# A change to a kernel

A Trainium2 kernel in raw Bass. Each change is traced through the code before it is run; then its result is given, and at the end why.

## The inputs

From the reference program:

~~~python
D_MODEL = 1024
BATCH = 1
SEQ = 1024
DEPTH = 1
D_MIX = D_MODEL
HEAD_DIM = 64
N_ATT_HEADS = 8
D_ATT = N_ATT_HEADS * HEAD_DIM
N_GM_GROUPS = 8
GM_GROUP_DIM = 64
D_GM = N_GM_GROUPS * GM_GROUP_DIM
BLOCK = 128
CHUNK = 128
D_IN = 3 * D_ATT + N_ATT_HEADS + 2 * D_GM
D_FF = ((8 * D_MODEL // 3 + 255) // 256) * 256
PLE_DIM = 256
EPS = 1e-6
NEG_INF = -1e30
kernel_name = "hybrid_fox_gmlp_sandwich_ple"
_drawn_inputs = setup_inputs
def setup_inputs(seed: int = 0) -> dict:
    key = jax.random.key(seed)
    ks = jax.random.split(key, 20)
    L = DEPTH
    f32 = jnp.float32
    def nrm(k, shape, scale):
        return jax.random.normal(k, shape, f32) * scale
    def gain(k, shape):
        return 1.0 + 0.05 * jax.random.normal(k, shape, f32)
    return {
        "x": jax.random.normal(ks[0], (BATCH, SEQ, D_MODEL), f32),
        "p": jax.random.normal(ks[1], (DEPTH, BATCH, SEQ, PLE_DIM), f32),
        "mix_pre_norm": gain(ks[2], (L, D_MODEL)),
        "mix_post_norm": gain(ks[3], (L, D_MODEL)),
        "w_in": nrm(ks[4], (L, D_MODEL, D_IN), D_MODEL ** -0.5),
        "b_forget": jax.random.uniform(ks[5], (L, N_ATT_HEADS), f32, 2.0, 6.0),
        "gm_v_norm": gain(ks[6], (L, D_GM)),
        "gm_w_s": nrm(ks[7], (L, N_GM_GROUPS, CHUNK, CHUNK), 0.5 * CHUNK ** -0.5),
        "gm_b_s": 1.0 + 0.05 * jax.random.normal(ks[8], (L, N_GM_GROUPS, CHUNK), f32),
        "mix_out_norm": gain(ks[9], (L, D_MIX)),
        "w_out": nrm(ks[10], (L, D_MIX, D_MODEL), D_MIX ** -0.5),
        "ffn_pre_norm": gain(ks[11], (L, D_MODEL)),
        "ffn_post_norm": gain(ks[12], (L, D_MODEL)),
        "w_ffn_in": nrm(ks[13], (L, D_MODEL, 2 * D_FF), D_MODEL ** -0.5),
        "w_ffn_out": nrm(ks[14], (L, D_FF, D_MODEL), D_FF ** -0.5),
        "w_ple": nrm(ks[15], (L, PLE_DIM, D_MODEL), PLE_DIM ** -0.5),
        "ple_norm": gain(ks[16], (L, D_MODEL)),
        "w_ple_gate": nrm(ks[17], (L, D_MODEL, D_MODEL), D_MODEL ** -0.5),
    }
def setup_inputs(seed=0):
    import zlib
    import numpy as np
    out = dict(_drawn_inputs(seed))
    spreads = {}
    factors = {'gm_v_norm': 19.009, 'ple_norm': 3.853, 'gm_b_s': 5.955, 'ffn_post_norm': 2.842}
    for name, (base, spread) in spreads.items():
        noise = np.random.default_rng([zlib.crc32(name.encode()), seed]).standard_normal(out[name].shape)
        drawn = base * np.exp(spread * noise) if base else spread * noise
        out[name] = __import__('jax').numpy.asarray(drawn.astype(out[name].dtype))
    for name, factor in factors.items():
        out[name] = (out[name] * factor).astype(out[name].dtype)
    return out
~~~

## The kernel

This version passes the check below. Parts that the changes do not touch are left out, as marked.

~~~python
import concourse.bass as bass
import numpy as np
from concourse import mybir
TOKENS, D_MODEL = 1024, 1024
HEADS, HEAD_DIM = 8, 64
D_ATT = HEADS * HEAD_DIM
GROUPS, GROUP_DIM, CHUNK = 8, 64, 128
D_GM = GROUPS * GROUP_DIM
D_FF = ((8 * D_MODEL // 3 + 255) // 256) * 256
PLE_DIM = 256
EPS = 1e-6
P = 128
TT = TOKENS // P
KT = D_MODEL // P
FT = D_FF // P
PAIRS = HEADS // 2
BANK = 512
UNIT = 1024
NT_COLS = D_MODEL // P
U_GATING, U_QK, U_MIX = 0, 12, 20
U_FFN = U_MIX + 8
U_PLE = U_FFN + 3 * FT
U_GATE = U_PLE + 2
UNITS = U_GATE + 8
RAW_SLOTS, WEIGHT_SLOTS = 2, 4
class Steps:
    def __init__(self, engine, semaphore):
        self.engine, self.semaphore, self.done, self.turn = engine, semaphore, 0, 0
    def __call__(self, instruction):
        instruction.then_inc(self.semaphore, 1)
        self.done += 1
        self.engine.wait_ge(self.semaphore, self.turn + self.done)
    def loop(self, i, per):
        self.start, self.per, self.turn = self.done, per, i * per
    def end_loop(self, turns):
        assert self.done - self.start == self.per
        self.done, self.turn = self.start + turns * self.per, 0
def build_trunk(nc, x, weights, w_forget, b_forget, p_t, ws_t, b_s, gains, gm_gain, c_scratch, out):
    fp32, fp32r, bf16 = mybir.dt.float32, mybir.dt.float32r, mybir.dt.bfloat16
    ALU, ACT, AX = mybir.AluOpType, mybir.ActivationFunctionType, mybir.AxisListType
    KB = 1024
# ... lines 42 to 44 left out
    def place(name, shape, dtype, region, kb=0.0):
        return nc.alloc_sbuf_tensor_at(name, [P, *shape], dtype, offset=at[region] + int(kb * KB))
# ... lines 47 to 54 left out
    v_raw = place("v_raw", [TT, D_ATT], fp32, "f", 32)
    vn = place("vn", [2, TT, D_GM], fp32r, "f", 48)
    qk_raw = place("qk_raw", [PAIRS, 2, TOKENS], fp32, "f", 48)
# ... lines 58 to 62 left out
    q2 = [place(f"q2_{a}", [TOKENS], fp32r, "hn", 32 + 4 * a) for a in range(2)]
    k2 = [place(f"k2_{a}", [2, TOKENS], fp32r, "hn", 40 + 8 * a) for a in range(2)]
    v2 = place("v2", [TT, 2, 2, HEAD_DIM], fp32r, "hn", 56)
# ... lines 66 to 97 left out
    ps = nc.alloc_psum_tensor("ps", [P, 8, BANK], fp32)
    def sem(name):
        return nc.alloc_semaphore(name)
    raw_in = [sem(f"raw_in{s}") for s in range(RAW_SLOTS)]
    high_made, w_ready, w_used = sem("high_made"), sem("w_ready"), sem("w_used")
# ... lines 103 to 115 left out
    qk_done, qk_out, f_done, f_logit, f_exp, f_ln, c_ready, c_out = (
        sem("qk_done"), sem("qk_out"), sem("f_done"), sem("f_logit"), sem("f_exp"), sem("f_ln"),
        sem("c_ready"), sem("c_out"))
    bias_in = [sem(f"bias_in{a}") for a in range(2)]
    heads_high, heads_ready = sem("heads_high"), sem("heads_ready")
    scores_done, scored, exped, p_moved, p_high, p_split = (
        sem("scores_done"), sem("scored"), sem("exped"), sem("p_moved"), sem("p_high"), sem("p_split"))
    pv_done, out_t_made, folded, attended = sem("pv_done"), sem("out_t_made"), sem("folded"), sem("attended")
# ... lines 124 to 130 left out
    gate_done, gate_out, pt_high, pt_ready = sem("gate_done"), sem("gate_out"), sem("pt_high"), sem("pt_ready")
    ple_done, e_out, e_squared, e_rooted, e_scaled, row_ready, stored = (
        sem("ple_done"), sem("e_out"), sem("e_squared"), sem("e_rooted"), sem("e_scaled"),
        sem("row_ready"), sem("stored"))
    G_PRE, G_MIX, G_POST, G_FFN, G_FFN_POST, G_PLE = range(6)
    SQRT_ALL, SQRT_HALF = 1.0 / D_MODEL, 1.0 / D_ATT
    TILES = [(a, q) for a in range(2) for q in range(TT)]
    PARTS = [q // 4 + 1 for _, q in TILES]
    PART_AT = [sum(PARTS[:j]) for j in range(len(TILES) + 1)]
    BLOCKS = len(TILES) // 2
    N_TILES, N_PARTS = len(TILES), PART_AT[-1]
    DEPTH = 5
    SPLIT_AT = {0: (1, 0), 1: (1, 1), 2: (1, 2), 4: (1, 3), 8: (0, 0), 9: (0, 1), 10: (0, 2), 11: (0, 3)}
    SPLITS = 4
    def lagged(turn, j, lag):
        if j >= lag:
            return (turn, j - lag) if j - lag < N_TILES else None
        return None if is_first(turn) else (turn - 1, j - lag + N_TILES)
    def is_first(turn):
        return isinstance(turn, int) and turn == 0
    def pairs_of_heads(engine, body):
        body(0, N_TILES)
        with engine.Fori(1, PAIRS - 1) as i:
            body(i, N_TILES)
        body(PAIRS - 1, N_TILES + DEPTH)
    def chunk_full(engine, done, chunk, first_unit, t):
        if t < TT - 1:
            engine.wait_ge(done, (TT - 1) * chunk + t + 1)
        else:
            engine.wait_ge(w_used, first_unit + 4 * chunk + 4)
    def tile_full(engine, done, tiles, unit, half):
        if half == 0:
            engine.wait_ge(done, tiles + 1)
        else:
            engine.wait_ge(w_used, unit + 1)
    block = nc.Block()
    with block:
        @block.sync
        def _(sp):
            for s in range(RAW_SLOTS):
                sp.dma_start(w_raw[:, s, :], weights[s]).then_inc(raw_in[s], 16)
            with sp.Fori(1, UNITS // RAW_SLOTS) as i:
                for s in range(RAW_SLOTS):
                    sp.wait_ge(w_ready, RAW_SLOTS * i + (s + 1 - RAW_SLOTS))
                    sp.dma_start(w_raw[:, s, :], weights[bass.ds(RAW_SLOTS * i + s, 1)][0]
                                 ).then_inc(raw_in[s], 16)
# ... lines 177 to 182 left out
        def _(pool):
            pool.memset(ident[:, :], 0.0).then_inc(consts_made, 1)
            pool.memset(ident_bf[:, :], 0.0).then_inc(consts_made, 1)
            pool.memset(causal_bf[:, :], 0.0).then_inc(consts_made, 1)
            pool.memset(fold[:, :], 0.0).then_inc(consts_made, 1)
            pool.memset(eps[:, :], EPS).then_inc(consts_made, 1)
            pool.wait_ge(consts_made, 5)
            for m in (ident, ident_bf):
                pool.affine_select(out=m[:, :], in_=m[:, :], compare_op=ALU.not_equal, fill=1.0, base=0,
# ... lines 192 to 194 left out
            for half in range(2):
                pool.wait_ge(consts_made, 8 + half)
                pool.affine_select(out=fold[:, :], in_=fold[:, :], compare_op=ALU.not_equal, fill=1.0,
                                   base=-HEAD_DIM * half, pattern=[[-1, HEAD_DIM]],
                                   channel_multiplier=1).then_inc(consts_made, 1)
            def split(u, s, raw_turn):
                raw, parts = w_raw[:, s % RAW_SLOTS, :], w_split[s % WEIGHT_SLOTS]
                pool.wait_ge(raw_in[s % RAW_SLOTS], raw_turn)
                pool.sem_inc(pool_passed, 1)
                pool.tensor_scalar(parts[:, 0, :], raw, 1.0, 1.0, ALU.mult, ALU.mult).then_inc(high_made, 1)
                pool.wait_ge(high_made, u + 1)
                pool.tensor_tensor(parts[:, 1, :], raw, parts[:, 0, :].bitcast(fp32),
                                   ALU.subtract).then_inc(w_ready, 1)
            def residual(t, posted, ready):
                pool.wait_ge(posted, t + 1)
                pool.tensor_tensor(h[:, t, :], h[:, t, :], y[:, t, :], ALU.add).then_inc(ready, 1)
            def split_in_turn(u):
                pool.wait_ge(w_used, u + 1 - WEIGHT_SLOTS)
                split(u, u % WEIGHT_SLOTS, 16 * (u // RAW_SLOTS + 1))
            def split_units(first, last):
                with pool.Fori(first // WEIGHT_SLOTS, last // WEIGHT_SLOTS) as i:
                    for s in range(WEIGHT_SLOTS):
                        pool.wait_ge(w_used, WEIGHT_SLOTS * i + (s + 1 - WEIGHT_SLOTS))
                        split(WEIGHT_SLOTS * i + s, s, 32 * i + 16 * (s // RAW_SLOTS + 1))
            for s in range(WEIGHT_SLOTS):
                split(s, s, 16 * (s // RAW_SLOTS + 1))
            pool.wait_ge(ws_in, 16)
            pool.affine_select(out=ws_raw[:, :, :], in_=ws_raw[:, :, :], compare_op=ALU.is_ge,
                               fill=0.0, base=0, pattern=[[0, GROUPS], [1, CHUNK]],
                               channel_multiplier=-1).then_inc(ws_masked, 1)
            pool.wait_ge(ws_masked, 1)
            pool.tensor_scalar(ws_split[:, 0, :, :], ws_raw[:, :, :], 1.0, 1.0, ALU.mult,
                               ALU.mult).then_inc(ws_high, 1)
            pool.wait_ge(ws_high, 1)
            pool.tensor_tensor(ws_split[:, 1, :, :], ws_raw[:, :, :],
                               ws_split[:, 0, :, :].bitcast(fp32), ALU.subtract).then_inc(ws_ready, 1)
            split_units(WEIGHT_SLOTS, U_FFN)
            for t in range(TT - 2):
                pool.wait_ge(h_in[t], 16)
                residual(t, h_posted, h_ready)
            split_in_turn(U_FFN)
            split_in_turn(U_FFN + 1)
            for t in range(TT - 2, TT):
                pool.wait_ge(h_in[t], 16)
                residual(t, h_posted, h_ready)
            split_in_turn(U_FFN + 2)
            split_in_turn(U_FFN + 3)
            split_units(U_FFN + 4, U_GATE)
            split_in_turn(U_GATE)
# ... lines 244 to 250 left out
        def _(pe):
            def products(bank, pairs, first=True, last=True):
                n = len(pairs)
                for j, (a_high, a_low, b_high, b_low) in enumerate(pairs):
                    nc.tensor.matmul(bank, a_high, b_high, start=first and j == 0, stop=False)
                    nc.tensor.matmul(bank, a_low, b_high, start=False, stop=False)
                    mm = nc.tensor.matmul(bank, a_high, b_low, start=False, stop=last and j == n - 1)
                return mm
            def turn(name, rows, t, slots=4):
                pe.wait_ge(norms[name]["scaled"], t + 1)
                if t >= 2:
                    pe.wait_ge(norms[name]["split"], t - 1)
                for k in range(KT):
                    mm = nc.tensor.transpose(ps[:, 4 + 2 * (t % 2) + k // 4, k % 4 * P:(k % 4 + 1) * P],
                                             rows[:, t % slots, k * P:(k + 1) * P], ident[:, :])
                mm.then_inc(norms[name]["turned"], 1)
            def share(first_unit, u, t, bank):
                slot, tok = w_split[(first_unit + u) % WEIGHT_SLOTS], slice(t * P, (t + 1) * P)
                return products(ps[:, bank, :],
                                [(hn[:, 0, k, tok], hn[:, 1, k, tok],
                                  slot[:, 0, k % 2 * BANK:(k % 2 + 1) * BANK],
                                  slot[:, 1, k % 2 * BANK:(k % 2 + 1) * BANK]) for k in (2 * u, 2 * u + 1)],
                                first=u == 0, last=u == 3)
            def natural(units, first_unit, done, free):
                for u in range(4):
                    pe.wait_ge(w_ready, units + u + 1)
                    for t in range(TT):
                        if u == 0:
                            free(t)
                        mm = share(first_unit, u, t, t)
                        if u == 3 and t < TT - 1:
                            mm.then_inc(done, 1)
                    mm.then_inc(w_used, 1)
            def whole_tile(first_unit, t, bank, done):
                for u in range(4):
                    pe.wait_ge(w_ready, first_unit + u + 1)
                    mm = share(first_unit, u, t, bank)
                mm.then_inc(done, 1)
            def last_tiles(first_unit, tiles, bank_of, done):
                for u in range(4):
                    for t in tiles:
                        mm = share(first_unit, u, t, bank_of(t))
                        if u == 3 and t < TT - 1:
                            mm.then_inc(done, 1)
                    mm.then_inc(w_used, 1)
            def norm_and_chunk(name, rows, first_unit, done, slots=4, turned=0, free=lambda t: None):
                for t in range(TT // 2):
                    upto = min(TT, 2 * t + 3)
                    while turned < upto:
                        turn(name, rows, turned, slots)
                        turned += 1
                    pe.wait_ge(norms[name]["split"], t + 1)
                    free(t)
                    whole_tile(first_unit, t, t, done)
                pe.wait_ge(norms[name]["split"], TT)
                last_tiles(first_unit, range(TT // 2, TT), lambda t: t, done)
# ... lines 307 to 329 left out
            def column_tile(slot, bank, done, free):
                for half in range(2):
                    free(half)
                    tok = slice(half * BANK, (half + 1) * BANK)
                    mm = products(ps[:, (bank + half) % 8, :],
                                  [(slot[:, 0, k * P:(k + 1) * P], slot[:, 1, k * P:(k + 1) * P],
                                    hn[:, 0, k, tok], hn[:, 1, k, tok]) for k in range(KT)])
                    mm.then_inc(done if half == 0 else w_used, 1)
# ... lines 338 to 363 left out
            def move_probs(turn_, j):
                a, q = TILES[j]
                pe.wait_ge(exped, N_TILES * turn_ + j + 1)
                for part in range(PARTS[j]):
                    n = PART_AT[j] + part
                    if n >= 2 or not is_first(turn_):
                        pe.wait_ge(p_split, N_PARTS * turn_ + n - 1)
                    for kt in range(4 * part, min(q + 1, 4 * part + 4)):
                        mm = nc.tensor.transpose(ps[:, 4 + n % 2, kt % 4 * P:(kt % 4 + 1) * P],
                                                 probs[:, j % 4, kt * P:(kt + 1) * P], ident[:, :])
                    mm.then_inc(p_moved, 1)
# ... lines 375 to 383 left out
                def high(kt, q0):
                    return nc.tensor.matmul(ps[:, 6, q0:256], v2[:, kt, a, :, :], part[:, 0, kt, q0:256],
                                            start=kt == last, stop=kt == 0, skip_group_check=True)
                def low(kt, q0):
                    nc.tensor.matmul(ps[0:HEAD_DIM, 6, q0:256], v2[:, kt, a, 0, :], part[:, 1, kt, q0:256],
                                     start=False, stop=False, skip_group_check=True)
# ... lines 390 to 395 left out
            def fold_out(turn_, m):
                pe.wait_ge(out_t_made, BLOCKS * turn_ + m + 1)
                if m >= 1 or not is_first(turn_):
                    pe.wait_ge(attended, BLOCKS * turn_ + m)
                for n in range(2):
                    mm = nc.tensor.matmul(ps[:, 7, n * HEAD_DIM:(n + 1) * HEAD_DIM],
                                          out_t[:, n * P:(n + 1) * P], fold[:, :], start=True, stop=True)
                mm.then_inc(folded, 1)
            def pe_steps(turn_, steps):
                for j in range(steps):
                    if j < N_TILES:
                        scores(turn_, j)
                    if at_ := lagged(turn_, j, 2):
                        move_probs(*at_)
                    if (at_ := lagged(turn_, j, 3)) and at_[1] % 2 == 1:
                        values(at_[0], at_[1] // 2)
                    if (at_ := lagged(turn_, j, 4)) and at_[1] % 2 == 1:
                        fold_out(at_[0], at_[1] // 2)
# ... lines 414 to 429 left out
            def half_tile(unit, bank, half, signal):
                tok, slot = slice(half * BANK, (half + 1) * BANK), w_split[unit % WEIGHT_SLOTS]
                products(ps[:, bank + half, :],
                         [(slot[:, 0, k * P:(k + 1) * P], slot[:, 1, k * P:(k + 1) * P],
                           hn[:, 0, k, tok], hn[:, 1, k, tok]) for k in range(KT)]).then_inc(signal, 1)
# ... lines 435 to 445 left out
            def inner(unit, slot, done, free):
                pe.wait_ge(w_ready, unit + 1)
                column_tile(w_split[slot % WEIGHT_SLOTS], 0 if done is a_done else 2, done, free)
# ... lines 449 to 468 left out
            def free_a(count):
                return lambda half: pe.wait_ge(a_out, count + half - 1)
            def free_b(count):
                return lambda half: pe.wait_ge(hid_made, count + half - 1)
# ... lines 473 to 485 left out
            def embedding(t):
                tok = slice(t * P, (t + 1) * P)
                if t >= 2:
                    pe.wait_ge(e_out, t - 1)
                for c in range(2):
                    cols = slice(c * BANK, (c + 1) * BANK)
                    mm = products(ps[:, 2 * (t % 2) + c, :],
                                  [(pt_split[k][:, 0, tok], pt_split[k][:, 1, tok],
                                    w_split[(U_PLE + k) % WEIGHT_SLOTS][:, 0, cols],
                                    w_split[(U_PLE + k) % WEIGHT_SLOTS][:, 1, cols]) for k in range(2)])
                mm.then_inc(*((ple_done, 1) if t < TT - 1 else (w_used, 2)))
# ... lines 497 to 511 left out
        def _(act):
# ... lines 513 to 519 left out
            act.dma_start(bs_col[:, :], b_s).then_inc(const_in, 16)
            act.dma_start(bf_col[0:HEADS, :], b_forget).then_inc(const_in, 16)
            def root(dst, src, scale):
                return act.activation(dst, src, ACT.Sqrt, bias=eps[:, 0:1], scale=scale)
            def statistics(norm, t, squared, rooted, src, scratch):
                act.activation(scratch, src, ACT.Square, accum_out=stat[:, norm, 0, 0, t:t + 1]).then_inc(squared, 1)
                act.wait_ge(squared, t + 1)
                root(stat[:, norm, 1, 0, t:t + 1], stat[:, norm, 0, 0, t:t + 1], SQRT_ALL).then_inc(rooted, 1)
            def evacuate(name, t):
                act.wait_ge(norms[name]["turned"], t + 1)
                for b in range(2):
                    act.activation(hn[:, 0, 4 * b:4 * b + 4, t * P:(t + 1) * P],
                                   ps[:, 4 + 2 * (t % 2) + b, :].rearrange("p (k c) -> p k c", k=4),
                                   ACT.Copy).then_inc(norms[name]["high"], 1)
            act.wait_ge(consts_made, 10)
            for t in range(TT + 2):
# ... lines 536 to 544 left out
            for n, dst in enumerate((gv, gu, v_raw)):
# ... lines 546 to 549 left out
                if n == 1:
# ... lines 551 to 553 left out
                    for t in range(TT):
                        act.wait_ge(vn_scaled, t + 1)
                        act.activation(vn[:, 0, t, :], gv[:, t, :], ACT.Copy).then_inc(vn_high, 1)
            act.wait_ge(f_logit, 1)
            z, e = forget[0:HEADS, 0, :], forget[0:HEADS, 1, :]
            step(act.activation(e, z, ACT.Abs))
            step(act.activation(e, e, ACT.Exp, scale=-1.0))
            act.activation(e, e, ACT.Ln, bias=1.0).then_inc(f_ln, 1)
            act.wait_ge(spatial_done, GROUPS)
            with act.Fori(0, 2) as i:
                for j in range(8):
                    pair, which, half = j // 4, j // 2 % 2, j % 2
                    tile_full(act, qk_done, 4 * i + j // 2, U_QK + 4 * i + j // 2, half)
                    act.activation(qk_raw[:, bass.ds(2 * i + pair, 1), which, half * BANK:(half + 1) * BANK]
                                   .rearrange("p a n -> p (a n)"),
                                   ps[:, (j + 2) % 8, :], ACT.Copy).then_inc(qk_out, 1)
            act.wait_ge(c_ready, 1)
            act.dma_start(c_scratch, forget[0:HEADS, 2, :]).then_inc(c_out, 16)
            def raw(which, turn_, a):
                rows = slice(a * HEAD_DIM, (a + 1) * HEAD_DIM)
                return qk_raw[rows, bass.ds(turn_, 1), which, :].rearrange("p a n -> p (a n)")
            def load_bias(turn_, a):
                act.dma_start(forget_bias[:, a, :],
                              c_scratch[bass.ds(2 * turn_ + a, 1), :].partition_broadcast(P)
                              ).then_inc(bias_in[a], 16)
            def split_head(turn_, a, n):
                own = slice(a * HEAD_DIM, (a + 1) * HEAD_DIM)
                other = slice((1 - a) * HEAD_DIM, (2 - a) * HEAD_DIM)
                if n == 0:
                    dst, src = q2[a][own, :], raw(0, turn_, a)
                elif n < 3:
                    dst, src = k2[a][own if n == 1 else other, 0, :], raw(1, turn_, a)
                else:
                    dst = v2[:, :, a, 0, :]
                    src = v_raw[:, :, bass.ds(turn_ * P + a * HEAD_DIM, HEAD_DIM)]
                act.activation(dst, src, ACT.Copy).then_inc(heads_high, 1)
            def exps(turn_, j):
                a, q = TILES[j]
                n = (q + 1) * P
                act.wait_ge(scored, N_TILES * turn_ + j + 1)
                act.activation(probs[:, j % 4, 0:n], probs[:, j % 4, 0:n], ACT.Exp, scale=-1.0,
                               bias=neg_max[:, j:j + 1], accum_out=row_sum[:, j:j + 1]).then_inc(exped, 1)
            def probs_high(turn_, j):
                a, q = TILES[j]
                m = j // 2
                if j % 2 == 0 and (m >= 2 or not is_first(turn_)):
                    act.wait_ge(pv_done, BLOCKS * turn_ + m - 1)
                for part in range(PARTS[j]):
                    n = PART_AT[j] + part
                    act.wait_ge(p_moved, N_PARTS * turn_ + n + 1)
                    k0, k1 = 4 * part, min(q + 1, 4 * part + 4)
                    act.activation(p_turned[m % 2][:, 0, k0:k1, q % 2 * P:(q % 2 + 1) * P],
                                   ps[:, 4 + n % 2, 0:(k1 - k0) * P].rearrange("p (k c) -> p k c", c=P),
                                   ACT.Copy).then_inc(p_high, 1)
            def out_t_copy(turn_, m):
                act.wait_ge(pv_done, BLOCKS * turn_ + m + 1)
                if m >= 1 or not is_first(turn_):
                    act.wait_ge(folded, BLOCKS * turn_ + m)
                act.activation(out_t[:, :], ps[:, 6, 0:256], ACT.Copy).then_inc(out_t_made, 1)
            def act_steps(turn_, steps):
                last = isinstance(turn_, int) and turn_ == PAIRS - 1
                for j in range(steps):
                    if at_ := lagged(turn_, j, 2):
                        probs_high(*at_)
                    if j < N_TILES:
                        exps(turn_, j)
                    if (at_ := lagged(turn_, j, 3)) and at_[1] % 2 == 1:
                        out_t_copy(at_[0], at_[1] // 2)
                    if j in SPLIT_AT:
                        a, n = SPLIT_AT[j]
                        if a == 1 and n == 0:
                            if not is_first(turn_):
                                act.wait_ge(scores_done, N_TILES * turn_)
                                act.wait_ge(scored, N_TILES * turn_)
                            load_bias(turn_, 1)
                        if a == 1 and n == 3 and not is_first(turn_):
                            act.wait_ge(pv_done, BLOCKS * turn_)
                        if a == 0 and not last and n == 0:
                            act.wait_ge(scored, N_TILES * turn_ + TT)
                            load_bias(turn_ + 1, 0)
                        if a == 0 and not last and n == 3:
                            act.wait_ge(pv_done, BLOCKS * turn_ + BLOCKS // 2)
                        if a == 1 or not last:
                            split_head(turn_ if a == 1 else turn_ + 1, a, n)
            act.wait_ge(c_out, 16)
            load_bias(0, 0)
            for n in range(SPLITS):
                split_head(0, 0, n)
            pairs_of_heads(act, act_steps)
            act.wait_ge(attended, BLOCKS * PAIRS)
            act.dma_start(gain[:, 0, :], gains[G_MIX:G_MIX + 1, :].partition_broadcast(P)).then_inc(gain_in, 16)
            act.dma_start(gain[:, 1, :], gains[G_POST:G_POST + 1, :].partition_broadcast(P)).then_inc(gain_in, 16)
            for t in range(TT + 2):
                if t < TT:
                    tok = slice(t * P, (t + 1) * P)
                    act.activation(junk[:, 0:D_ATT].rearrange("p (a c) -> p a c", a=PAIRS), qk_raw[:, :, 0, tok],
                                   ACT.Square, accum_out=stat[:, 1, 0, 0, t:t + 1]).then_inc(norms["mix"]["squared"], 1)
                    act.activation(junk[:, D_ATT:], gu[:, t, :], ACT.Square,
                                   accum_out=stat[:, 1, 0, 1, t:t + 1]).then_inc(norms["mix"]["squared"], 1)
                    act.wait_ge(norms["mix"]["squared"], 2 * t + 2)
# ... lines 654 to 661 left out
            def mix_evacuate(c, t):
                chunk_full(act, mix_done, c, U_MIX, t)
                act.activation(y[:, t, c * BANK:(c + 1) * BANK], ps[:, t if c == 0 else t % 4, :], ACT.Copy
                               ).then_inc(mix_out, 1)
            def norm_statistics(name, norm, t, ready):
                act.wait_ge(ready, t + 1)
                statistics(norm, t, norms[name]["squared"], norms[name]["rooted"], h[:, t, :], junk[:, :])
# ... lines 669 to 682 left out
            def hidden(tile, unit, first=False):
                for half in range(2):
                    tile_full(act, a_done, tile, unit, half)
                    if not first:
                        act.wait_ge(hid_made, 2 * tile + half - 1)
                    act.activation(silu_a[:, half, :], ps[:, half, :], ACT.Silu).then_inc(a_out, 1)
            def hidden_high(slot, tile, outs):
                if outs is not None:
                    act.wait_ge(w_used, outs)
                for half in range(2):
                    act.wait_ge(hid_made, 2 * tile + half + 1)
                    act.activation(hid[slot][:, 0, half * BANK:(half + 1) * BANK], hid_raw[:, half, :],
                                   ACT.Copy).then_inc(hid_high, 1)
            hidden(0, U_FFN, True)
            hidden_high(0, 0, None)
# ... lines 698 to 739 left out
        def _(dve):
            step = Steps(dve, dve_step)
            def low_parts(name, t):
                for b in range(2):
                    dve.wait_ge(norms[name]["high"], 2 * t + b + 1)
                    hi = hn[:, 0, 4 * b:4 * b + 4, t * P:(t + 1) * P].bitcast(fp32)
                    ins = dve.tensor_tensor(hn[:, 1, 4 * b:4 * b + 4, t * P:(t + 1) * P],
                                            ps[:, 4 + 2 * (t % 2) + b, :].rearrange("p (k c) -> p k c", k=4),
                                            hi, ALU.subtract)
                ins.then_inc(norms[name]["split"], 1)
            def inverse(norm, t, halves=1):
                step(dve.reciprocal(stat[:, norm, 2, 0:halves, t:t + 1], stat[:, norm, 1, 0:halves, t:t + 1]))
            def slot_turned(name, t, slots=4):
                if t >= slots:
                    dve.wait_ge(norms[name]["turned"], t + 1 - slots)
# ... lines 755 to 782 left out
            dve.tensor_tensor(wf_split[:, 1, :, :], wf_raw[:, :, :], wf_split[:, 0, :, :].bitcast(fp32),
                              ALU.subtract).then_inc(wf_ready, 1)
            dve.wait_ge(var_rooted, 1)
            step(dve.reciprocal(g_inv[:, :], g_var[:, :]))
            for t in range(TT + 1):
                if t < TT:
                    groups = gv[:, t, :].rearrange("p (g c) -> p g c", g=GROUPS)
                    gs = slice(t * GROUPS, (t + 1) * GROUPS)
                    step(dve.tensor_tensor(groups, groups,
                                           g_inv[:, gs].unsqueeze(2).broadcast_to([P, GROUPS, GROUP_DIM]),
                                           ALU.mult))
                    dve.tensor_tensor(gv[:, t, :], gv[:, t, :], gain[:, 1, 0:D_GM], ALU.mult).then_inc(vn_scaled, 1)
                if t >= 1:
                    dve.wait_ge(vn_high, t)
                    dve.tensor_tensor(vn[:, 1, t - 1, :], gv[:, t - 1, :], vn[:, 0, t - 1, :].bitcast(fp32),
                                      ALU.subtract).then_inc(vn_ready, 1)
            z, ln1p, c_row = forget[0:HEADS, 0, :], forget[0:HEADS, 1, :], forget[0:HEADS, 2, :]
            dve.wait_ge(f_done, 1)
# ... lines 801 to 804 left out
            for g in range(GROUPS):
                dve.wait_ge(spatial_done, g + 1)
                ch = slice(g * GROUP_DIM, (g + 1) * GROUP_DIM)
                dve.scalar_tensor_tensor(out=gu[:, :, ch], in0=ps[:, (g + 2) % 8, :].rearrange("p (n c) -> p n c", n=TT),
                                         scalar=bs_col[:, g:g + 1], in1=gu[:, :, ch],
                                         op0=ALU.add, op1=ALU.mult).then_inc(spatial_out, 1)
            dve.wait_ge(f_ln, 1)
            step(dve.scalar_tensor_tensor(out=ln1p, in0=z, scalar=0.0, in1=ln1p, op0=ALU.min, op1=ALU.subtract))
            step(dve.memset(z, 0.0))
            step(dve.tensor_tensor_scan(c_row, ln1p, z, 0.0, ALU.add, ALU.add))
            dve.tensor_scalar(c_row, c_row, -float(HEAD_DIM) ** 0.5, None, ALU.mult).then_inc(c_ready, 1)
            def score(turn_, j):
                a, q = TILES[j]
                n = (q + 1) * P
                if q == 0:
                    dve.wait_ge(bias_in[a], 16 * turn_ + 16)
                if at_ := lagged(turn_, j, 4):
                    dve.wait_ge(p_moved, N_PARTS * at_[0] + PART_AT[at_[1] + 1])
                dve.wait_ge(scores_done, N_TILES * turn_ + j + 1)
                dve.sem_inc(dve_passed, 1)
                src = ps[:, 2 * (j % 2):2 * (j % 2) + 2, :].rearrange("p b c -> p (b c)")[:, 0:n]
                dve.tensor_tensor_reduce(probs[:, j % 4, 0:n], src, forget_bias[:, a, 0:n],
                                         -float(HEAD_DIM) ** -0.5, 3e38, ALU.add, ALU.min,
                                         neg_max[:, j:j + 1]).then_inc(scored, 1)
            def probs_low(turn_, j):
                a, q = TILES[j]
                for part in range(PARTS[j]):
                    n = PART_AT[j] + part
                    dve.wait_ge(p_high, N_PARTS * turn_ + n + 1)
                    k0, k1 = 4 * part, min(q + 1, 4 * part + 4)
                    cols = slice(q % 2 * P, (q % 2 + 1) * P)
                    both = p_turned[j // 2 % 2]
                    dve.tensor_tensor(both[:, 1, k0:k1, cols],
                                      ps[:, 4 + n % 2, 0:(k1 - k0) * P].rearrange("p (k c) -> p k c", c=P),
                                      both[:, 0, k0:k1, cols].bitcast(fp32), ALU.subtract).then_inc(p_split, 1)
            def attend(turn_, m):
                a, blk = divmod(m, TT // 2)
                dve.wait_ge(exped, N_TILES * turn_ + 2 * m + 2)
                step(dve.reciprocal(row_inv[:, 2 * m:2 * m + 2], row_sum[:, 2 * m:2 * m + 2]))
                dve.wait_ge(folded, BLOCKS * turn_ + m + 1)
                for n in range(2):
                    t = 2 * blk + n
                    col = t * P + a * HEAD_DIM
                    ins = dve.tensor_scalar(qk_raw[:, bass.ds(turn_, 1), 0, col:col + HEAD_DIM].rearrange("p a n -> p (a n)"),
                                            ps[:, 7, n * HEAD_DIM:(n + 1) * HEAD_DIM],
                                            row_inv[:, 2 * m + n:2 * m + n + 1], None, ALU.mult)
                ins.then_inc(attended, 1)
            def raw(which, turn_, a):
                rows = slice(a * HEAD_DIM, (a + 1) * HEAD_DIM)
                return qk_raw[rows, bass.ds(turn_, 1), which, :].rearrange("p a n -> p (a n)")
            def split_head(turn_, a, n):
                own = slice(a * HEAD_DIM, (a + 1) * HEAD_DIM)
                other = slice((1 - a) * HEAD_DIM, (2 - a) * HEAD_DIM)
                if n == 0:
                    dst, src, hi = q2[a][other, :], raw(0, turn_, a), q2[a][own, :]
                elif n < 3:
                    dst, src, hi = k2[a][own if n == 1 else other, 1, :], raw(1, turn_, a), k2[a][own, 0, :]
                else:
                    dst, hi = v2[:, :, a, 1, :], v2[:, :, a, 0, :]
                    src = v_raw[:, :, bass.ds(turn_ * P + a * HEAD_DIM, HEAD_DIM)]
                dve.wait_ge(heads_high, SPLITS * (2 * turn_ + a) + n + 1)
                dve.tensor_tensor(dst, src, hi.bitcast(fp32), ALU.subtract).then_inc(heads_ready, 1)
            def dve_steps(turn_, steps):
                last = isinstance(turn_, int) and turn_ == PAIRS - 1
                if not isinstance(turn_, int):
                    step.loop(turn_ - 1, BLOCKS)
                for j in range(steps):
                    if j < N_TILES:
                        score(turn_, j)
                    if at_ := lagged(turn_, j, 2):
                        probs_low(*at_)
                    if j in SPLIT_AT:
                        a, n = SPLIT_AT[j]
                        if a == 1:
                            split_head(turn_, a, n)
                        elif not last:
                            split_head(turn_ + 1, a, n)
                    if (at_ := lagged(turn_, j, 4)) and at_[1] % 2 == 1:
                        attend(at_[0], at_[1] // 2)
                if not isinstance(turn_, int):
                    step.end_loop(PAIRS - 2)
            for n in range(SPLITS):
                split_head(0, 0, n)
            pairs_of_heads(dve, dve_steps)
            dve.wait_ge(attended, BLOCKS * PAIRS)
            dve.wait_ge(gain_in, 48)
            for t in range(TT + 2):
                if t < TT:
                    dve.wait_ge(norms["mix"]["rooted"], t + 1)
                    inverse(1, t, 2)
                    slot_turned("mix", t)
                    tok = slice(t * P, (t + 1) * P)
                    for half, src in enumerate((qk_raw[:, :, 0, tok], gu[:, t, :])):
                        cols = slice(half * D_ATT, (half + 1) * D_ATT)
                        dst, g = xn_mix[:, t % 4, cols], gain[:, 0, cols]
# ... lines 900 to 907 left out
            def post(norm, t, rooted, posted):
                dve.wait_ge(rooted, t + 1)
                inverse(norm, t)
                dve.scalar_tensor_tensor(out=y[:, t, :], in0=y[:, t, :], scalar=stat[:, norm, 2, 0, t:t + 1],
                                         in1=gain[:, 1, :], op0=ALU.mult, op1=ALU.mult).then_inc(posted, 1)
            for t in range(TT + 3):
                if t >= 3:
# ... lines 915 to 927 left out
            def hidden(slot, tile, unit):
                for half in range(2):
# ... lines 930 to 932 left out
                    dve.tensor_tensor(hid_raw[:, half, :], ps[:, 2 + half, :], silu_a[:, half, :],
                                      ALU.mult).then_inc(hid_made, 1)
                for half in range(2):
                    cols = slice(half * BANK, (half + 1) * BANK)
                    dve.wait_ge(hid_high, 2 * tile + half + 1)
                    dve.tensor_tensor(hid[slot][:, 1, cols], hid_raw[:, half, :],
                                      hid[slot][:, 0, cols].bitcast(fp32), ALU.subtract).then_inc(hid_ready, 1)
                dve.wait_ge(hid_ready, 2 * tile + 2)
            def add_out(turn_, last_unit, copy=False):
# ... lines 942 to 956 left out
            def embedding_low(k):
                dve.wait_ge(pt_high, k + 1)
                dve.tensor_tensor(pt_split[k][:, 1, :], pt_raw[:, k, :], pt_split[k][:, 0, :].bitcast(fp32),
                                  ALU.subtract).then_inc(pt_ready, 1)
# ... lines 961 to 998 left out
def kernel(x, p, mix_pre_norm, mix_post_norm, w_in, b_forget, gm_v_norm, gm_w_s, gm_b_s, mix_out_norm,
# ... lines 1000 to 1005 left out
    def chunk(w):
        return w.reshape(-1, 2, P, BANK).transpose(0, 2, 1, 3).reshape(-1, P, UNIT)
    def columns(w):
        return w.reshape(1, KT, P, P).transpose(0, 2, 1, 3).reshape(1, P, UNIT)
# ... lines 1010 to 1039 left out
    for name, value in arrays.items():
        arrays[name] = value = np.ascontiguousarray(value)
        aps[name] = nc.dram_tensor(name, value.shape, mybir.dt.from_np(value.dtype), kind="ExternalInput").ap()
    c_scratch = nc.dram_tensor("c_scratch", (HEADS, TOKENS), fp32).ap()
    out = nc.dram_tensor("out", (TOKENS, D_MODEL), fp32, kind="ExternalOutput").ap()
# ... lines 1045 to 1048 left out
~~~

## The check

Each version is built for the chip and then run in the instruction-level simulator with its race detector on. The run must end, and the outputs must be finite and agree with the reference within bounds. A version can fail by a data race, a semaphore race, a deadlock, NaN or inf, wrong values, a read of memory that it has not written, or a refusal by the build. The simulator fills memory that was never written with NaN and refuses most reads of bytes that still belong to an earlier tile.

## Change 1, to the kernel above

~~~diff
--- before.py
+++ after.py
@@ -140,7 +140,6 @@
     BLOCKS = len(TILES) // 2
     N_TILES, N_PARTS = len(TILES), PART_AT[-1]
     DEPTH = 5
-    SPLIT_AT = {0: (1, 0), 1: (1, 1), 2: (1, 2), 4: (1, 3), 8: (0, 0), 9: (0, 1), 10: (0, 2), 11: (0, 3)}
     SPLITS = 4
     def lagged(turn, j, lag):
         if j >= lag:
@@ -148,6 +147,19 @@
         return None if is_first(turn) else (turn - 1, j - lag + N_TILES)
     def is_first(turn):
         return isinstance(turn, int) and turn == 0
+    def head_operand(turn_, a, n):
+        own = slice(a * HEAD_DIM, (a + 1) * HEAD_DIM)
+        other = slice((1 - a) * HEAD_DIM, (2 - a) * HEAD_DIM)
+        if n == 0:
+            return q2[a][own, :], q2[a][other, :], head_raw(0, turn_, a), q2[a][own, :]
+        if n < 3:
+            rows = own if n == 1 else other
+            return k2[a][rows, 0, :], k2[a][rows, 1, :], head_raw(1, turn_, a), k2[a][own, 0, :]
+        return (v2[:, :, a, 0, :], v2[:, :, a, 1, :],
+                v_raw[:, :, bass.ds(turn_ * P + a * HEAD_DIM, HEAD_DIM)], v2[:, :, a, 0, :])
+    def head_raw(which, turn_, a):
+        rows = slice(a * HEAD_DIM, (a + 1) * HEAD_DIM)
+        return qk_raw[rows, bass.ds(turn_, 1), which, :].rearrange("p a n -> p (a n)")
     def pairs_of_heads(engine, body):
         body(0, N_TILES)
         with engine.Fori(1, PAIRS - 1) as i:
@@ -228,7 +240,24 @@
             pool.wait_ge(ws_high, 1)
             pool.tensor_tensor(ws_split[:, 1, :, :], ws_raw[:, :, :],
                                ws_split[:, 0, :, :].bitcast(fp32), ALU.subtract).then_inc(ws_ready, 1)
-            split_units(WEIGHT_SLOTS, U_FFN)
+            split_units(WEIGHT_SLOTS, U_MIX + WEIGHT_SLOTS)
+            def split_head(turn_, a):
+                for n in range(SPLITS):
+                    high, low, src, near = head_operand(turn_, a, n)
+                    if turn_ > 0 and n == 0:
+                        pool.wait_ge(scores_done, N_TILES * (turn_ - 1) + (a + 1) * TT)
+                    if turn_ > 0 and n == 3:
+                        pool.wait_ge(pv_done, BLOCKS * (turn_ - 1) + (a + 1) * TT // 2)
+                    pool.wait_ge(heads_ready, SPLITS * (2 * turn_ + a) + n)
+                    pool.tensor_scalar(high, src, 1.0, 1.0, ALU.mult, ALU.mult).then_inc(heads_high, 1)
+                    pool.wait_ge(heads_high, SPLITS * (2 * turn_ + a) + n + 1)
+                    pool.tensor_tensor(low, src, near.bitcast(fp32), ALU.subtract).then_inc(heads_ready, 1)
+            pool.wait_ge(qk_out, 4 * PAIRS)
+            pool.wait_ge(w_ready, U_MIX + WEIGHT_SLOTS)
+            for head in range(1, HEADS):
+                split_head(head // 2, head % 2)
+            pool.wait_ge(heads_ready, SPLITS * HEADS)
+            split_units(U_MIX + WEIGHT_SLOTS, U_FFN)
             for t in range(TT - 2):
                 pool.wait_ge(h_in[t], 16)
                 residual(t, h_posted, h_ready)
@@ -569,24 +598,10 @@
                                    ps[:, (j + 2) % 8, :], ACT.Copy).then_inc(qk_out, 1)
             act.wait_ge(c_ready, 1)
             act.dma_start(c_scratch, forget[0:HEADS, 2, :]).then_inc(c_out, 16)
-            def raw(which, turn_, a):
-                rows = slice(a * HEAD_DIM, (a + 1) * HEAD_DIM)
-                return qk_raw[rows, bass.ds(turn_, 1), which, :].rearrange("p a n -> p (a n)")
             def load_bias(turn_, a):
                 act.dma_start(forget_bias[:, a, :],
                               c_scratch[bass.ds(2 * turn_ + a, 1), :].partition_broadcast(P)
                               ).then_inc(bias_in[a], 16)
-            def split_head(turn_, a, n):
-                own = slice(a * HEAD_DIM, (a + 1) * HEAD_DIM)
-                other = slice((1 - a) * HEAD_DIM, (2 - a) * HEAD_DIM)
-                if n == 0:
-                    dst, src = q2[a][own, :], raw(0, turn_, a)
-                elif n < 3:
-                    dst, src = k2[a][own if n == 1 else other, 0, :], raw(1, turn_, a)
-                else:
-                    dst = v2[:, :, a, 0, :]
-                    src = v_raw[:, :, bass.ds(turn_ * P + a * HEAD_DIM, HEAD_DIM)]
-                act.activation(dst, src, ACT.Copy).then_inc(heads_high, 1)
             def exps(turn_, j):
                 a, q = TILES[j]
                 n = (q + 1) * P
@@ -619,26 +634,18 @@
                         exps(turn_, j)
                     if (at_ := lagged(turn_, j, 3)) and at_[1] % 2 == 1:
                         out_t_copy(at_[0], at_[1] // 2)
-                    if j in SPLIT_AT:
-                        a, n = SPLIT_AT[j]
-                        if a == 1 and n == 0:
-                            if not is_first(turn_):
-                                act.wait_ge(scores_done, N_TILES * turn_)
-                                act.wait_ge(scored, N_TILES * turn_)
-                            load_bias(turn_, 1)
-                        if a == 1 and n == 3 and not is_first(turn_):
-                            act.wait_ge(pv_done, BLOCKS * turn_)
-                        if a == 0 and not last and n == 0:
-                            act.wait_ge(scored, N_TILES * turn_ + TT)
-                            load_bias(turn_ + 1, 0)
-                        if a == 0 and not last and n == 3:
-                            act.wait_ge(pv_done, BLOCKS * turn_ + BLOCKS // 2)
-                        if a == 1 or not last:
-                            split_head(turn_ if a == 1 else turn_ + 1, a, n)
+                    if j == 1:
+                        if not is_first(turn_):
+                            act.wait_ge(scored, N_TILES * turn_)
+                        load_bias(turn_, 1)
+                    if j == TT + 1 and not last:
+                        act.wait_ge(scored, N_TILES * turn_ + TT)
+                        load_bias(turn_ + 1, 0)
             act.wait_ge(c_out, 16)
             load_bias(0, 0)
             for n in range(SPLITS):
-                split_head(0, 0, n)
+                high, low, src, near = head_operand(0, 0, n)
+                act.activation(high, src, ACT.Copy).then_inc(heads_high, 1)
             pairs_of_heads(act, act_steps)
             act.wait_ge(attended, BLOCKS * PAIRS)
             act.dma_start(gain[:, 0, :], gains[G_MIX:G_MIX + 1, :].partition_broadcast(P)).then_inc(gain_in, 16)
@@ -849,23 +856,7 @@
                                             ps[:, 7, n * HEAD_DIM:(n + 1) * HEAD_DIM],
                                             row_inv[:, 2 * m + n:2 * m + n + 1], None, ALU.mult)
                 ins.then_inc(attended, 1)
-            def raw(which, turn_, a):
-                rows = slice(a * HEAD_DIM, (a + 1) * HEAD_DIM)
-                return qk_raw[rows, bass.ds(turn_, 1), which, :].rearrange("p a n -> p (a n)")
-            def split_head(turn_, a, n):
-                own = slice(a * HEAD_DIM, (a + 1) * HEAD_DIM)
-                other = slice((1 - a) * HEAD_DIM, (2 - a) * HEAD_DIM)
-                if n == 0:
-                    dst, src, hi = q2[a][other, :], raw(0, turn_, a), q2[a][own, :]
-                elif n < 3:
-                    dst, src, hi = k2[a][own if n == 1 else other, 1, :], raw(1, turn_, a), k2[a][own, 0, :]
-                else:
-                    dst, hi = v2[:, :, a, 1, :], v2[:, :, a, 0, :]
-                    src = v_raw[:, :, bass.ds(turn_ * P + a * HEAD_DIM, HEAD_DIM)]
-                dve.wait_ge(heads_high, SPLITS * (2 * turn_ + a) + n + 1)
-                dve.tensor_tensor(dst, src, hi.bitcast(fp32), ALU.subtract).then_inc(heads_ready, 1)
             def dve_steps(turn_, steps):
-                last = isinstance(turn_, int) and turn_ == PAIRS - 1
                 if not isinstance(turn_, int):
                     step.loop(turn_ - 1, BLOCKS)
                 for j in range(steps):
@@ -873,18 +864,14 @@
                         score(turn_, j)
                     if at_ := lagged(turn_, j, 2):
                         probs_low(*at_)
-                    if j in SPLIT_AT:
-                        a, n = SPLIT_AT[j]
-                        if a == 1:
-                            split_head(turn_, a, n)
-                        elif not last:
-                            split_head(turn_ + 1, a, n)
                     if (at_ := lagged(turn_, j, 4)) and at_[1] % 2 == 1:
                         attend(at_[0], at_[1] // 2)
                 if not isinstance(turn_, int):
                     step.end_loop(PAIRS - 2)
             for n in range(SPLITS):
-                split_head(0, 0, n)
+                high, low, src, near = head_operand(0, 0, n)
+                dve.wait_ge(heads_high, n + 1)
+                dve.tensor_tensor(low, src, near.bitcast(fp32), ALU.subtract).then_inc(heads_ready, 1)
             pairs_of_heads(dve, dve_steps)
             dve.wait_ge(attended, BLOCKS * PAIRS)
             dve.wait_ge(gain_in, 48)
~~~

### Trace

1. Hunks in order.
 - `SPLIT_AT` is removed.
 - `head_operand` and `head_raw` are added. They return views of `q2`, `k2`, `v2`, `qk_raw`, `v_raw`.
 - Pool: `split_units(4, 28)` becomes `split_units(4, 24)`. A `split_head` runs for heads 1 to 7 with waits on `qk_out`, `w_ready`, `scores_done`, `pv_done`, `heads_ready`, `heads_high`, followed by `split_units(24, 28)`.
 - ACT: its `raw` and `split_head` go. `load_bias` moves to j == 1 and j == 9, and only head 0's high copies stay.
 - DVE: its `split_head` goes, both the definition and the calls at the `SPLIT_AT` steps. Head 0's low parts stay.

2. Operands. For n == 0, high goes to `q2[a][own]` and low to `q2[a][other]`, with `near` being `q2[a][own]`. For n == 1 the k rows are `own`; for n == 2 they are `other`, with `near` still `k2[a][own, 0]`. For n == 3 the operands are the `v2` halves of `a`. These match the removed ACT and DVE operands one by one. All are in SBUF, so Pool may touch them, and `tensor_scalar` into fp32r followed by a bitcast subtract is the form already used by Pool's `split`. Outputs on the other 64 partitions start at 0 or 64. The Trainium skill does not say that Pool refuses an output that starts on other partitions than its input.

3. Counts for the hand-over. ACT raises `heads_high` to 4 and DVE raises `heads_ready` to 4. Head 1, n = 0 on Pool waits `heads_ready >= 4*1+0 = 4`, writes high, increments to 5, waits 5, writes low, and raises `heads_ready` to 5. Head 4 (turn 2, a = 0), n = 2 waits 18 and then `heads_high >= 19`. Head 7, n = 3 waits 31 and ends at 32, which `pool.wait_ge(heads_ready, SPLITS * HEADS)` expects. Could ACT's and Pool's increments mix? No: Pool's first increment follows DVE's fourth, which followed `heads_high >= 4`.

4. First inputs. `qk_out` takes 2 trips of 8 increments, so 16, which is `4 * PAIRS`. All of `qk_raw` is therefore written, and `v_raw` was written earlier on ACT's queue. The q2, k2 and v2 bytes lie in the upper half of the `hn` region. The qk products that read it had to finish before the evacuations counted in `qk_out`. Head 1 is covered.

5. Reuse of q2, k2, v2. Head (1, 0) waits `scores_done >= 16*0 + 8`, and head (1, 1) waits 16. Head (3, 1) waits 48, with `pv_done >= 8*2 + 8 = 24` before v2. `(a + 1) * TT // 2` gives 4 and 8. The removed ACT waits had the same thresholds in substance: `N_TILES * turn_`, `scored >= N_TILES * turn_ + TT`, `BLOCKS * turn_`, and `+ BLOCKS // 2`. The bodies of `scores` and `values` are partly left out, so where they wait on `heads_ready` is not visible in full. Overwriting operands still in use is guarded.

6. Bias loads. At j == 1 ACT has already run `exps(turn, 1)`, whose `scored` wait exceeds `16*turn`, so `forget_bias[:, 1]` is no longer being read by the previous turn. At j == 9 the wait is `scored >= 16*turn + 8`. DVE reads a = 1 at j = 8 behind `bias_in[1]`, which was issued at j = 1. This holds.

7. Could the weights stop? `split_units(4, 24)` needs `w_used` up to 20, and those are units before the mix. Units 24 to 27 wait for attention to finish on Pool, and PE needs mix units only after attention. ACT's `Fori` waits on no head split, and Pool's `scores_done` and `pv_done` waits refer to earlier heads. No cycle appears.

8. The removed split blocks also gave an order: DVE's `split_head(turn_, 1, 0)` at j = 0 stood in DVE's own queue ahead of `attend`, whose `step` waits for DVE's own earlier compute before its write. Who writes `qk_raw` during attention? `attend` does: `dve.tensor_scalar(qk_raw[:, bass.ds(turn_, 1), 0, col:col + HEAD_DIM]...)`. It writes all 128 partitions of plane `which = 0`, the raw q plane, at columns `t*128 + a*64`.
 For turn 0, m = 0, this is columns 0:64 and 128:192 on partitions 0 to 127, at step j = 5, where `lagged(turn_, 5, 4)` gives tile 1.
 Pool's head 1, n = 0 reads `head_raw(0, 0, 1)`, which is partitions 64 to 127 of that same plane, columns 0 to 1023. It reads it twice, once for high and once for low. The bytes overlap.

9. Is there an order between those two? `attend(0, 0)` waits `exped >= 2` and `folded >= 1`.
 - `exped` comes from ACT's `exps`, behind `scored` from DVE.
 - `folded` comes from PE, behind `out_t_made`, which comes from ACT behind `pv_done >= 1`.
 - `probs_low` waits `p_high`, from ACT behind `p_moved`.
 None of these printed waits names head 1's split. Those scores and values use head 0's q2, k2 and v2, finished at `heads_ready = 4`; head 1's q needs 5.

10. Could the unseen part of `scores` or `values` wait for 5 or more before block 0? Its text is unchanged. In the earlier code DVE's `split_head(0, 1, 0)` followed `score(0, 0)`, so a wait for 5 in PE's first score would have blocked that code. A later tile of head 0 could carry such a wait, but nothing it reads would call for one. PE's need for head 1 begins at j = 8 (`TILES[8]` has a = 1), three steps after the first `attend`.

11. The reverse order is absent too. Pool waits on neither `attended` nor `folded`, and such a wait would only put the read after the overwrite. The engines have their own instruction streams and synchronise only through semaphores, as the Trainium skill's architecture page states, so Pool being early by habit is not an order.

12. Turn 1 has the same hole. Head (1, 1), n = 0 waits `scores_done >= 16`, then reads plane 0 of pair 1, while `attend(1, 0)` writes its columns 0:64 and 128:192 on partitions 64 to 127. It must also queue behind head (1, 0)'s n = 3. Turn 3 repeats this for pair 3. If Pool were late, attention output would be split as q, giving wrong values. The k plane (`which = 1`) and `v_raw` are not written by `attend`.

13. Weighing. Counts, reuse guards, bias loads and weight progress close. The removed DVE split, with the `step` wait of `attend` behind it, guarded raw q of each odd head from `attend` of the even head, and no printed semaphore replaces it. The accesses are a Pool read and a DVE write of the same SBUF bytes, and they are unordered on every schedule, so the race detector should meet them in turn 0. Wrong values would depend on timing and rank below. The forecast is a data race; the left-out waits in `scores` and `values` are the main reservation.

Verdict before the run: it fails with a data race (chance of passing: 9 in 100).

### Result

The version failed with a data race.

~~~text
RaceCondition: Single-core race (core 0)
WRITE(qk_raw_62) without proper synchronization with prior op READ(qk_raw_62) which is Pool instruction #68, but this WRITE is only synchronized with Pool instructions through #58.
Prior Instruction I-280 :  PL TensorTensor wait:S[heads_high]>=5 out=[dt.float32r@q2_1_70_set:[[1024, 64], [1, 1024]]] in=[dt.float32@qk_raw_62_set+524288:[[8192, 64], [1, 1024]], dt.float32@q2_1_70_set+65536:[[1024, 64], [1, 1024]]] op=AluOpType.subtract  update:S[heads_ready]++1
Current Instruction I-6528 : DVE TensorScalarPtr wait:S[folded]>=1 out=[dt.float32@qk_raw_62_set:[[8192, 128], [1, 64]]] in=[dt.float32@ps_set+3584:[[4096, 128], [1, 64]], dt.float32@row_inv_101_set:[[16, 128], [1, 1]]] op0=AluOpType.mult reverse0=False op1=AluOpType.bypass reverse1=False apply_transpose=False is_tensor_scalar_addr=False is_scalar_tensor_tensor=False is_tensor_tensor_scan=False negate_second_output=False 
~~~

## Trying a fix

Step 8 found it: I-280, Pool's low subtract for head 1, reads `qk_raw`, and I-6528, `attend(0, 0)`, writes it behind `folded>=1`. DVE is ordered through Pool #58, not #68. The first `attend` of every pair needs a `heads_ready` wait for the odd head's q.

~~~diff
--- before.py
+++ after.py
@@ -849,4 +849,6 @@
                 dve.wait_ge(exped, N_TILES * turn_ + 2 * m + 2)
                 step(dve.reciprocal(row_inv[:, 2 * m:2 * m + 2], row_sum[:, 2 * m:2 * m + 2]))
+                if m == 0:
+                    dve.wait_ge(heads_ready, SPLITS * (2 * turn_ + 1) + 1)
                 dve.wait_ge(folded, BLOCKS * turn_ + m + 1)
                 for n in range(2):
~~~

The wait asks for 5, 13, 21 and 29, each reached when Pool has read the odd head's raw q twice; later `attend` calls follow in DVE's queue. A deadlock is the new risk, but Pool needs only `scores_done` of the previous turn and `pv_done` counts reached earlier, so no cycle appears. Later `heads_ready` increments come after the counted ones. A second fault in the left-out waits of `scores` or `values` remains possible, though a pass is likelier. Chance of passing: 85 in 100.

The patched version passed the check.

The run confirms that the wait closes the race without a deadlock; the patched version was not run on a chip. The patch cures the fault and keeps the split on Pool, giving up only the freedom of each pair's first `attend`, and of what follows it in DVE's stream, to run ahead of the odd head's q split. The forecast's "Pool needs only" is too narrow: Pool's splits also stand behind `pool.wait_ge(qk_out, 4 * PAIRS)`, `pool.wait_ge(w_ready, U_MIX + WEIGHT_SLOTS)` and their own `heads_ready` and `heads_high` waits.

## Why change 1 failed

The rule is that engines are ordered only by semaphores, and that unsynchronised access to the same memory is a real hazard; it comes from the Trainium skill's architecture page. Before change 1, DVE did the low-part subtract itself, after ACT's copy, and `attend` came later in the same stream and waited in its `step` for DVE's own earlier compute before it wrote, so both reads were over by then. Change 1 left no wait that orders Pool's two reads before `attend`, so a chip could split attention output as q; the failing version was not run on one.

The trace in hindsight. The forecast was right; steps 8 and 9 decided it.

Step 7 does not name what makes units 24 to 27 wait for attention. The `heads_ready >= 32` gate alone would not, because the last split waits `pv_done >= 24` of 32. `split_units(24, 28)` also waits `w_used >= 21` to 24, which needs mix units 20 to 23 to have been used, and those come after attention. The step's conclusion of no cycle stands, and the patched version is consistent with it.

Steps 4, 5, 7, 9 and 10 rested partly on left-out lines. The failure settles step 10's doubt: no hidden wait in `scores` or `values` gave the order. Step 12's repeat in later turns was not reported; the patched version closes it with the same wait, in turn 2 as well, which the step leaves unnamed.

To carry over. When a read moves from one engine to another, list the later writes to its source that the old code kept behind it, by the old engine's own waits or by other engines' waits on its semaphores, and look for a semaphore wait, or a chain of them, that now orders each write on another engine after the read.
